# AdaLN modulation matmuls regrouped into column-tiled fp32 sets with a dedicated PSUM bank

A Trainium2 kernel in Tile, reviewed for correctness before it was run.

## The reference

~~~python
import functools
import jax, jax.numpy as jnp
from jax import lax
import numpy as np
D_MODEL = 1024
BATCH = 1
SEQ = 1024
DEPTH = 1
DEC_BATCH = 8
DEC_SEQ = 16
PAST_LEN = 256
CHUNK = 64
D_MIX = D_MODEL
D_ATT = D_MIX // 2
HEAD_DIM = 64
N_HEADS = D_ATT // HEAD_DIM
D_CONV = D_MIX - D_ATT
CONV_WIDTH = 31
CONV_STATE = CONV_WIDTH - 1
D_FF = 2816
Q_BLOCK = 128
N_MOD = 9
EPS = 1e-6
D_IN = 3 * D_ATT + N_HEADS + 2 * D_CONV
kernel_name = "fox_conformer_hybrid_stream_step"
def _rms(x, g):
    xf = x.astype(jnp.float32)
    y = xf * lax.rsqrt(jnp.mean(xf * xf, axis=-1, keepdims=True) + EPS)
    return (y * g.astype(jnp.float32)).astype(x.dtype)
def _layernorm(x, g, b):
    xf = x.astype(jnp.float32)
    mu = jnp.mean(xf, axis=-1, keepdims=True)
    var = jnp.mean(jnp.square(xf - mu), axis=-1, keepdims=True)
    return ((xf - mu) * lax.rsqrt(var + EPS) * g.astype(jnp.float32) + b.astype(jnp.float32)).astype(x.dtype)
def _modulate(x, g, shift, scale):
    return _rms(x, g) * (1 + scale[:, None, :]) + shift[:, None, :]
def _adaln(c, w_ada, b_ada):
    return jnp.split(jax.nn.silu(c) @ w_ada + b_ada, N_MOD, axis=-1)
def _swiglu(h, w_up, w_down):
    a, b = jnp.split(h @ w_up, 2, axis=-1)
    return (jax.nn.silu(a) * b) @ w_down
def _project_in(h, w_in, b_f, g_q, g_k):
    B, T = h.shape[:2]
    z = h @ w_in
    q, k, v, fl, u = jnp.split(z, [D_ATT, 2 * D_ATT, 3 * D_ATT, 3 * D_ATT + N_HEADS], axis=-1)
    q = _rms(q.reshape(B, T, N_HEADS, HEAD_DIM), g_q)
    k = _rms(k.reshape(B, T, N_HEADS, HEAD_DIM), g_k)
    v = v.reshape(B, T, N_HEADS, HEAD_DIM)
    logf = jax.nn.log_sigmoid((fl + b_f).astype(jnp.float32))
    a, gt = jnp.split(u, 2, axis=-1)
    u = a * jax.nn.sigmoid(gt)
    return q, k, v, logf, u
def _fox_attend(q, F_q, k, v, F_k, q_pos, k_pos):
    s = jnp.einsum('bqhd,bkhd->bhqk', q, k, preferred_element_type=jnp.float32) * (HEAD_DIM ** -0.5)
    s = s + (jnp.swapaxes(F_q, 1, 2)[..., :, None] - jnp.swapaxes(F_k, 1, 2)[..., None, :])
    s = jnp.where(k_pos[None, :] <= q_pos[:, None], s, -jnp.inf)
    p = jax.nn.softmax(s, axis=-1)
    return jnp.einsum('bhqk,bkhd->bqhd', p.astype(v.dtype), v)
def _fox_prompt(q, k, v, logf):
    B, T = q.shape[:2]
    F = jnp.cumsum(logf, axis=1)
    nb = T // Q_BLOCK
    qb = q.reshape(B, nb, Q_BLOCK, N_HEADS, HEAD_DIM).swapaxes(0, 1)
    Fb = F.reshape(B, nb, Q_BLOCK, N_HEADS).swapaxes(0, 1)
    k_pos = jnp.arange(T)
    def block(args):
        qi, Fi, i = args
        q_pos = i * Q_BLOCK + jnp.arange(Q_BLOCK)
        return _fox_attend(qi, Fi, k, v, F, q_pos, k_pos)
    o = lax.map(block, (qb, Fb, jnp.arange(nb)))
    return o.swapaxes(0, 1).reshape(B, T, N_HEADS, HEAD_DIM)
def _fox_sample(q, k, v, logf, cache_k, cache_v, cache_logf):
    L, T = cache_k.shape[1], q.shape[1]
    kk = jnp.concatenate([cache_k.astype(k.dtype), k], axis=1)
    vv = jnp.concatenate([cache_v.astype(v.dtype), v], axis=1)
    F = jnp.cumsum(jnp.concatenate([cache_logf.astype(jnp.float32), logf], axis=1), axis=1)
    q_pos = L + jnp.arange(T)
    k_pos = jnp.arange(L + T)
    return _fox_attend(q, F[:, L:], kk, vv, F, q_pos, k_pos)
def _dwconv(u_pad, conv_w, conv_b):
    y = lax.conv_general_dilated(u_pad, conv_w[:, None, :].astype(u_pad.dtype), window_strides=(1,),
                                 padding='VALID', dimension_numbers=('NWC', 'WIO', 'NWC'),
                                 feature_group_count=D_CONV)
    return y + conv_b
def _mix_out(o, u_pad, conv_w, conv_b, conv_ln_g, conv_ln_b, w_out):
    B, T = o.shape[:2]
    y = jax.nn.silu(_layernorm(_dwconv(u_pad, conv_w, conv_b), conv_ln_g, conv_ln_b))
    return jnp.concatenate([o.reshape(B, T, D_ATT), y], axis=-1) @ w_out
def _mixer_prompt(h, w_in, b_f, g_q, g_k, conv_w, conv_b, conv_ln_g, conv_ln_b, w_out):
    q, k, v, logf, u = _project_in(h, w_in, b_f, g_q, g_k)
    o = _fox_prompt(q, k, v, logf)
    u_pad = jnp.concatenate([jnp.zeros((u.shape[0], CONV_STATE, D_CONV), u.dtype), u], axis=1)
    out = _mix_out(o, u_pad, conv_w, conv_b, conv_ln_g, conv_ln_b, w_out)
    return out, (k, v, logf, u_pad[:, -CONV_STATE:])
def _mixer_sample(h, cache_k, cache_v, cache_logf, state_conv, w_in, b_f, g_q, g_k,
                  conv_w, conv_b, conv_ln_g, conv_ln_b, w_out):
    q, k, v, logf, u = _project_in(h, w_in, b_f, g_q, g_k)
    o = _fox_sample(q, k, v, logf, cache_k, cache_v, cache_logf)
    u_pad = jnp.concatenate([state_conv.astype(u.dtype), u], axis=1)
    out = _mix_out(o, u_pad, conv_w, conv_b, conv_ln_g, conv_ln_b, w_out)
    return out, (k, v, logf, u_pad[:, -CONV_STATE:])
def _layer(x, c, mixer_fn, w_ada, b_ada, g_ffn1, w_up1, w_down1, g_mix, g_ffn2, w_up2, w_down2, g_final):
    sh1, sc1, gt1, sh2, sc2, gt2, sh3, sc3, gt3 = _adaln(c, w_ada, b_ada)
    x = x + 0.5 * gt1[:, None, :] * _swiglu(_modulate(x, g_ffn1, sh1, sc1), w_up1, w_down1)
    m, states = mixer_fn(_modulate(x, g_mix, sh2, sc2))
    x = x + gt2[:, None, :] * m
    x = x + 0.5 * gt3[:, None, :] * _swiglu(_modulate(x, g_ffn2, sh3, sc3), w_up2, w_down2)
    return _rms(x, g_final), states
def setup_inputs(seed: int = 0) -> dict:
    key = jax.random.key(seed)
    ks = jax.random.split(key, 32)
    f32 = jnp.float32
    nrm = lambda k, shape, s: jax.random.normal(k, shape, f32) * s
    gain = lambda k, shape: 1.0 + 0.02 * jax.random.normal(k, shape, f32)
    return {
        "x_prompt": nrm(ks[0], (BATCH, SEQ, D_MODEL), 1.0),
        "x_sample": nrm(ks[1], (DEC_BATCH, DEC_SEQ, D_MODEL), 1.0),
        "c_prompt": nrm(ks[2], (BATCH, D_MODEL), 1.0),
        "c_sample": nrm(ks[3], (DEC_BATCH, D_MODEL), 1.0),
        "cache_k": nrm(ks[4], (DEPTH, DEC_BATCH, PAST_LEN, N_HEADS, HEAD_DIM), 1.0),
        "cache_v": nrm(ks[5], (DEPTH, DEC_BATCH, PAST_LEN, N_HEADS, HEAD_DIM), 1.0),
        "cache_logf": jax.nn.log_sigmoid(4.0 + jax.random.normal(ks[6], (DEPTH, DEC_BATCH, PAST_LEN, N_HEADS), f32)),
        "state_conv": nrm(ks[7], (DEPTH, DEC_BATCH, CONV_STATE, D_CONV), 0.5),
        "w_ada": nrm(ks[8], (DEPTH, D_MODEL, N_MOD * D_MODEL), 0.5 * D_MODEL ** -0.5),
        "b_ada": nrm(ks[9], (DEPTH, N_MOD * D_MODEL), 0.02),
        "g_ffn1": gain(ks[10], (DEPTH, D_MODEL)),
        "w_up1": nrm(ks[11], (DEPTH, D_MODEL, 2 * D_FF), D_MODEL ** -0.5),
        "w_down1": nrm(ks[12], (DEPTH, D_FF, D_MODEL), D_FF ** -0.5),
        "g_mix": gain(ks[13], (DEPTH, D_MODEL)),
        "w_in": nrm(ks[14], (DEPTH, D_MODEL, D_IN), D_MODEL ** -0.5),
        "b_f": 2.0 + 4.0 * jax.random.uniform(ks[15], (DEPTH, N_HEADS), f32),
        "g_q": gain(ks[16], (DEPTH, HEAD_DIM)),
        "g_k": gain(ks[17], (DEPTH, HEAD_DIM)),
        "conv_w": nrm(ks[18], (DEPTH, CONV_WIDTH, D_CONV), CONV_WIDTH ** -0.5),
        "conv_b": nrm(ks[19], (DEPTH, D_CONV), 0.02),
        "conv_ln_g": gain(ks[20], (DEPTH, D_CONV)),
        "conv_ln_b": nrm(ks[21], (DEPTH, D_CONV), 0.02),
        "w_out": nrm(ks[22], (DEPTH, D_MIX, D_MODEL), D_MIX ** -0.5),
        "g_ffn2": gain(ks[23], (DEPTH, D_MODEL)),
        "w_up2": nrm(ks[24], (DEPTH, D_MODEL, 2 * D_FF), D_MODEL ** -0.5),
        "w_down2": nrm(ks[25], (DEPTH, D_FF, D_MODEL), D_FF ** -0.5),
        "g_final": gain(ks[26], (DEPTH, D_MODEL)),
    }
def reference(x_prompt, x_sample, c_prompt, c_sample, cache_k, cache_v, cache_logf, state_conv,
              w_ada, b_ada, g_ffn1, w_up1, w_down1, g_mix, w_in, b_f, g_q, g_k,
              conv_w, conv_b, conv_ln_g, conv_ln_b, w_out, g_ffn2, w_up2, w_down2, g_final):
    xp, xs = x_prompt, x_sample
    kp, vp, fp, cp, ksm, vsm, fsm, csm = [], [], [], [], [], [], [], []
    for l in range(DEPTH):
        mix_w = (w_in[l], b_f[l], g_q[l], g_k[l], conv_w[l], conv_b[l], conv_ln_g[l], conv_ln_b[l], w_out[l])
        layer_w = (w_ada[l], b_ada[l], g_ffn1[l], w_up1[l], w_down1[l], g_mix[l],
                   g_ffn2[l], w_up2[l], w_down2[l], g_final[l])
        prompt_mixer = functools.partial(_mixer_prompt, w_in=mix_w[0], b_f=mix_w[1], g_q=mix_w[2], g_k=mix_w[3],
                                         conv_w=mix_w[4], conv_b=mix_w[5], conv_ln_g=mix_w[6],
                                         conv_ln_b=mix_w[7], w_out=mix_w[8])
        sample_mixer = functools.partial(_mixer_sample, cache_k=cache_k[l], cache_v=cache_v[l],
                                         cache_logf=cache_logf[l], state_conv=state_conv[l],
                                         w_in=mix_w[0], b_f=mix_w[1], g_q=mix_w[2], g_k=mix_w[3],
                                         conv_w=mix_w[4], conv_b=mix_w[5], conv_ln_g=mix_w[6],
                                         conv_ln_b=mix_w[7], w_out=mix_w[8])
        xp, (k1, v1, f1, c1) = _layer(xp, c_prompt, prompt_mixer, *layer_w)
        xs, (k2, v2, f2, c2) = _layer(xs, c_sample, sample_mixer, *layer_w)
        kp.append(k1); vp.append(v1); fp.append(f1); cp.append(c1)
        ksm.append(k2); vsm.append(v2); fsm.append(f2); csm.append(c2)
    k_prompt, v_prompt = jnp.stack(kp, 0), jnp.stack(vp, 0)
    logf_prompt, conv_prompt = jnp.stack(fp, 0), jnp.stack(cp, 0)
    k_sample, v_sample = jnp.stack(ksm, 0), jnp.stack(vsm, 0)
    logf_sample, conv_sample = jnp.stack(fsm, 0), jnp.stack(csm, 0)
    return (xp, xs, k_prompt, v_prompt, logf_prompt, conv_prompt, k_sample, v_sample, logf_sample, conv_sample)
_first_inputs = setup_inputs
def setup_inputs(seed=0):
    import zlib
    import numpy as np
    out = dict(_first_inputs(seed))
    spreads = {}
    factors = {'cache_logf': 200.0,
     'g_ffn1': 8.0,
     'g_q': 200.0,
     'g_k': 23.143,
     'conv_b': 8.0,
     'conv_ln_g': 64.0,
     'conv_ln_b': 172.916,
     'g_ffn2': 23.074,
     'g_final': 21.771,
     'cache_k': 4.151,
     'cache_v': 4.262}
    for name, (base, spread) in spreads.items():
        noise = np.random.default_rng([zlib.crc32(name.encode()), seed]).standard_normal(out[name].shape)
        drawn = base * np.exp(spread * noise) if base else spread * noise
        out[name] = __import__('jax').numpy.asarray(drawn.astype(out[name].dtype))
    for name, factor in factors.items():
        out[name] = (out[name] * factor).astype(out[name].dtype)
    return out
_narrow_inputs = setup_inputs
def setup_inputs(seed=0):
    out = dict(_narrow_inputs(seed))
    wider = {'cache_logf': 7.45, 'g_q': 5.98, 'g_k': 3.2, 'g_final': 3.15}
    for name, times in wider.items():
        mean = out[name].mean()
        out[name] = (mean + times * (out[name] - mean)).astype(out[name].dtype)
    return out
_drawn_inputs = setup_inputs
def setup_inputs(seed=0):
    import zlib
    import numpy as np
    out = dict(_drawn_inputs(seed))
    spreads = {}
    factors = {}
    for name, (base, spread) in spreads.items():
        noise = np.random.default_rng([zlib.crc32(name.encode()), seed]).standard_normal(out[name].shape)
        drawn = base * np.exp(spread * noise) if base else spread * noise
        out[name] = __import__('jax').numpy.asarray(drawn.astype(out[name].dtype))
    for name, factor in factors.items():
        out[name] = (out[name] * factor).astype(out[name].dtype)
    return out
~~~

## The kernel before

This version passed the check below.

Parts that the change does not touch are left out, as marked.

~~~python
from contextlib import ExitStack
import concourse.bass as bass
import concourse.tile as tile
from concourse import mybir
from concourse._compat import with_exitstack
from concourse.masks import make_identity
F32 = mybir.dt.float32
F32R = mybir.dt.float32r
BF16 = mybir.dt.bfloat16
AF = mybir.ActivationFunctionType
ALU = mybir.AluOpType
AX = mybir.AxisListType
PSUM = bass.MemoryType.PSUM
DRAM = bass.MemoryType.DRAM
P = 128
D = 1024
KD = D // P
SEQ = 1024
NS = 8
TS = 16
NTOK = SEQ + NS * TS
C = 384
NC3 = NTOK // C
DFF = 2816
NF = DFF // P
H = 8
DH = 64
DA = H * DH
DC = 512
CW = 31
ST = CW - 1
PAST = 256
LK = PAST + TS
EPS = 1e-6
NEG = -1e30
U_OFF = 3 * DA + H
WSL = 4 * 264
@with_exitstack
def trunk_layer(
    ctx: ExitStack,
    tc: tile.TileContext,
    x_prompt, x_sample, c_prompt, c_sample, cache_k, cache_v, cache_logf, state_conv,
    w_ada, b_ada, g_ffn1, w_up1, w_down1, g_mix, w_in, b_f, g_q, g_k,
    conv_w, conv_b, conv_ln_g, conv_ln_b, w_out, g_ffn2, w_up2, w_down2, g_final,
    y_prompt, y_sample, k_prompt, v_prompt, f_prompt, s_prompt,
    k_sample, v_sample, f_sample, s_sample,
):
    nc = tc.nc
    pe, act, dve, pool_e, sp = nc.tensor, nc.scalar, nc.vector, nc.gpsimd, nc.sync
    def open_pool(name, side, bufs=1, **kw):
        m = tc.tile_pool(name=name, bufs=bufs, side=side, reuse_waits="tile", **kw)
        return m, m.__enter__()
    def close_pool(m):
        m.__exit__(None, None, None)
    const = ctx.enter_context(tc.tile_pool(name="const", bufs=1, side="left"))
    xp = ctx.enter_context(tc.tile_pool(name="xp", bufs=1, side="left"))
    tp = ctx.enter_context(tc.tile_pool(name="tp", bufs=4, side="left"))
    dram = ctx.enter_context(tc.tile_pool(name="dram", bufs=1, space=DRAM))
    def tmp(n, name="tmp", p=P):
        t = tp.tile([P, 768], F32, tag="tmp", name=name)
        return t[:p, :n]
    def r32(ap):
        return ap.bitcast(F32)
    pending = []
    def defer(n, f):
        pending.append([n, f])
    def tick():
        for e in pending:
# ... lines 69 to 74 left out
    def flush():
        while pending:
            tick()
    class Stream:
        def __init__(self, blocks):
            self.blocks, self.raw, self.hl = blocks, {}, {}
            self.nd = self.ns = 0
            self.sub = pool_e
        def dma(self, n):
            while self.nd < min(n, self.limit):
                src, a, b = self.blocks[self.nd]
                t = self.pool.tile([P, WSL], F32, tag="raw", name="raw", bufs=3)
                v = t[:, :a * b].rearrange("p (a b) -> p a b", b=b)
                sp.dma_start(v, src)
                self.raw[self.nd] = t[:, :a * b]
                self.nd += 1
        def split(self, n):
            while self.ns < min(n, self.limit):
                self.dma(self.ns + 1)
                _, a, b = self.blocks[self.ns]
                raw = self.raw.pop(self.ns)
                hi = self.pool.tile([P, WSL], F32R, tag="wh", name="wh", bufs=4)
                lo = self.pool.tile([P, WSL], F32R, tag="wl", name="wl", bufs=4)
                act.copy(hi[:, :a * b], raw)
                self.sub.tensor_sub(lo[:, :a * b], raw, r32(hi[:, :a * b]))
                self.hl[self.ns] = tuple(
                    t[:, :a * b].rearrange("p (a b) -> p a b", b=b) for t in (hi, lo)
                )
                self.ns += 1
                self.dma(self.ns + 3)
        def take(self, i):
            self.split(i + 1)
            return self.hl.pop(i)
    def kpn(ap):
        return ap.rearrange("(k p) n -> p k n", p=P)
    def ffn_units():
        u = [("U", 0), ("U", 1)]
        for g in range(NF // 2):
            if 2 * g + 2 < NF:
                u.append(("U", 2 * g + 2))
            u.append(("D", g))
            if 2 * g + 3 < NF:
                u.append(("U", 2 * g + 3))
        return u
    def ffn_blocks(wu, wd):
        out = []
        for kind, i in ffn_units():
            if kind == "U":
                out.append((kpn(wu[:, i * P:(i + 1) * P]), KD, P))
                out.append((kpn(wu[:, DFF + i * P:DFF + (i + 1) * P]), KD, P))
            else:
                for f in (2 * i, 2 * i + 1):
                    out.append((wd[f * P:(f + 1) * P, :].unsqueeze(1), 1, D))
        return out
    QKV = [(1280, 264), (1024, 256), (512, 256), (768, 256), (0, 256), (256, 256)]
    blocks = ffn_blocks(w_up1, w_down1)
    b_u = len(blocks)
    for ct in range(4):
        for half in range(2):
            o = U_OFF + half * DC + ct * P
            blocks.append((kpn(w_in[:, o:o + P]), KD, P))
    b_qkv = len(blocks)
    for c0, n in QKV:
        for kq in range(2):
            blocks.append((kpn(w_in[kq * 512:(kq + 1) * 512, c0:c0 + n]), 4, n))
    b_out = len(blocks)
    for half in range(2):
        for n in range(4):
            blocks.append((kpn(w_out[half * 512:(half + 1) * 512, n * 256:(n + 1) * 256]), 4, 256))
    b_f2 = len(blocks)
    blocks += ffn_blocks(w_up2, w_down2)
    ws = Stream(blocks)
    ident = const.tile([P, P], F32, name="ident")
    identb = const.tile([P, P], BF16, name="identb")
    ones = const.tile([P, P], F32, name="ones")
    onesr = const.tile([P, P], F32R, name="onesr")
    maskd = const.tile([P, P], BF16, name="maskd")
    eps = const.tile([P, 1], F32, name="eps")
    vecs = const.tile([P, 108], F32, name="vecs")
    cw = const.tile([P, 4, CW], F32, name="cw")
    gqc = const.tile([P, 1], F32, name="gqc")
    gkb = const.tile([P, DH], F32, name="gkb")
    bfb = const.tile([P, H], F32, name="bfb")
    mods = const.tile([P, 72, 9], F32, name="mods")
    amod = const.tile([P, 3, KD, 9], F32, name="amod")
    hgate = const.tile([P, 2, KD, 9], F32, name="hgate")
    cst = const.tile([P, KD, 18], F32R, name="cst")
    xt = [xp.tile([P, KD, C], F32, name=f"x{c}") for c in range(NC3)]
    bada = vecs[:, 0:72]
    gnorm = [vecs[:, 72 + 8 * i:80 + 8 * i] for i in range(3)]
    convb, lng, lnb = (vecs[:, 96 + 4 * i:100 + 4 * i] for i in range(3))
    qd = dram.tile([SEQ, DA], F32, name="qd")
    kd = dram.tile([SEQ, DA], F32, name="kd")
    vd = dram.tile([NTOK, DA], F32, name="vd")
    nfd = dram.tile([H, SEQ], F32, name="nfd")
    nfsd = dram.tile([H, NS, LK], F32, name="nfsd")
    mps, ps = open_pool("ps", "left", space=PSUM)
    nb = 8
    def bank(name="b"):
        return ps.tile([P, 512], F32, tag="b", name=name, bufs=nb)
    man = tc.manual_schedule(engines={mybir.EngineType.PE})
    man.__enter__()
    mw, wp = open_pool("w1", "left")
    ws.pool, ws.limit = wp, b_out
    mh, hp = open_pool("h1", "left")
    ma, adp = open_pool("ada", "right")
    mpro, pro = open_pool("pro", "right")
    xrows = [x_prompt[0, i * P:(i + 1) * P, :] for i in range(8)] + [x_sample.rearrange("s t d -> (s t) d")]
    cwide = pro.tile([9, D], F32, tag="cw", name="cwide")
    vrow = pro.tile([80, P], F32, tag="vrow", name="vrow")
    vrow2 = adp.tile([28, P], F32, tag="vrow2", name="vrow2")
    cst32 = pro.tile([P, KD, 9], F32, tag="cst32", name="cst32")
    xin = {}
    def load_x(i):
        xin[i] = pro.tile([P, D], F32, tag="xin", name="xin", bufs=3)
        sp.dma_start(xin[i], xrows[i])
    def load_small():
        for i, v in enumerate((g_mix, g_ffn2)):
            sp.dma_start(vrow2[8 * i:8 + 8 * i, :], v[0].rearrange("(r p) -> r p", p=P))
        for i, v in enumerate((conv_b, conv_ln_g, conv_ln_b)):
            sp.dma_start(vrow2[16 + 4 * i:20 + 4 * i, :], v[0].rearrange("(r p) -> r p", p=P))
        for j in range(2):
            sp.dma_start(gqc[j * DH:(j + 1) * DH, :], g_q.rearrange("o d -> d o"))
        sp.dma_start(gkb, g_k.to_broadcast([P, DH]))
        sp.dma_start(bfb, b_f.to_broadcast([P, H]))
    sp.dma_start(cwide[0:1, :], c_prompt)
    sp.dma_start(cwide[1:9, :], c_sample)
# ... lines 202 to 207 left out
    dve.tensor_copy(onesr, ones)
    dve.memset(eps, EPS)
    dve.tensor_copy(identb, ident)
    pool_e.memset(maskd, 0.0)
    pool_e.affine_select(out=maskd, in_=maskd, pattern=[[-1, P]], compare_op=ALU.is_ge, fill=NEG, base=0, channel_multiplier=1)
    def T(out, in_):
        pe.transpose(out, in_, ident[:in_.shape[0], :in_.shape[0]])
    act.activation(cwide, cwide, AF.Silu)
    pc = bank("pc")
    for k in range(KD):
        T(pc[:, k * 9:(k + 1) * 9], cwide[:, k * P:(k + 1) * P])
    pcv = pc[:, :72].rearrange("p (k s) -> p k s", s=9)
    act.copy(cst[:, :, 0:9], pcv)
    dve.tensor_copy(cst32, pcv)
    dve.tensor_sub(cst[:, :, 9:18], pcv, r32(cst[:, :, 0:9]))
    def place_vec():
        pv = bank("pv")
        T(pv[:, :80], vrow)
        act.copy(vecs[:, :80], pv[:, :80])
    def place_small():
        pv = bank("pv")
        T(pv[:, :28], vrow2)
        act.copy(vecs[:, 80:], pv[:, :28])
        dve.tensor_scalar(gqc, gqc, DH ** -0.5, None, ALU.mult)
    def place_x(i, t):
        c, o = divmod(i, 3)
        for hf in range(2):
            b = bank("xb")
            for k in range(4):
                T(b[:, k * P:(k + 1) * P], t[:, (hf * 4 + k) * P:(hf * 4 + k + 1) * P])
            dst = xt[c][:, hf * 4:hf * 4 + 4, o * P:(o + 1) * P]
            src = b.rearrange("p (k t) -> p k t", t=P)
            if hf or c:
                act.copy(dst, src)
            else:
                dve.tensor_copy(dst, src)
    ADA_ORDER = [2, 0, 3, 1, 4, 5] + list(range(6, 18))
    def finish_mod(j):
        m, ks = j // 2, slice(4 * (j % 2), 4 * (j % 2) + 4)
        sl = mods[:, 4 * j:4 * j + 4, :]
        if m in (1, 4, 7):
            i = m // 3
            dve.scalar_tensor_tensor(
                amod[:, i, ks], sl, 1.0, gnorm[i][:, ks].unsqueeze(2).to_broadcast([P, 4, 9]), ALU.add, ALU.mult)
        elif m in (2, 8):
            dve.tensor_scalar(hgate[:, m // 8, ks], sl, 0.5, None, ALU.mult)
    ada_raw = {}
    KORD = [6, 7, 0, 1, 2, 3, 4, 5]
    def ada_load(n):
        if n < 18 * KD and n not in ada_raw:
            j, k = ADA_ORDER[n // KD], KORD[n % KD]
            t = adp.tile([P, 512], F32, tag="araw", name="araw", bufs=3)
            sp.dma_start(t, w_ada[0, k * P:(k + 1) * P, j * 512:(j + 1) * 512])
            ada_raw[n] = t
    def ada_bulk(g, tag):
        j = ADA_ORDER[g]
        for n in range(g * KD, g * KD + 2):
            ada_load(n)
        t = hp.tile([P, 6, 512], F32, tag=tag, name="abulk")
        sp.dma_start(t, kpn(w_ada[0, :6 * P, j * 512:(j + 1) * 512]))
        for k in range(6):
            ada_raw[g * KD + 2 + k] = t[:, k]
    FULL = 2
    NA = 18 * KD
    ada_q, ada_t, ada_n, ada_p = [], [], [0], [None]
    def ada_split():
        n = ada_n[0]
        ada_n[0] += 1
        if n >= 4 * KD - 2:
            for q in range(max(n, 4 * KD), n + 3):
                ada_load(q)
        raw = ada_raw.pop(n)
        if n < FULL * KD:
            ada_q.append((n, raw, None))
            return
        hi = adp.tile([P, 512], F32R, tag="ahi", name="ahi", bufs=3)
        lo = adp.tile([P, 512], F32R, tag="alo", name="alo", bufs=3)
        act.copy(hi, raw)
        (pool_e if n >= 4 * KD else dve).tensor_sub(lo, raw, r32(hi))
        ada_q.append((n, hi, lo))
    def ada_mm():
        n, hi, lo = ada_q.pop(0)
        j, k = ADA_ORDER[n // KD], KORD[n % KD]
        first, last = n % KD == 0, n % KD == KD - 1
        if first:
            ada_p[0] = bank("pa")
        pa = ada_p[0]
        if lo is None:
            r = 9
            pe.matmul(pa[:r, :], lhsT=cst32[:, k, :], rhs=hi, start=first, stop=last)
        else:
            r = 18
            pe.matmul(pa[:r, :], lhsT=cst[:, k, :], rhs=hi, start=first, stop=False)
            pe.matmul(pa[:r, :], lhsT=cst[:, k, :], rhs=lo, start=False, stop=last)
        if last:
            ev = tmp(512, "ev", r)
            act.copy(ev, pa[:r, :])
            ada_t.append((j, r, ev))
    def ada_tail():
        j, r, ev = ada_t.pop(0)
        pt = bank("pt")
        for i in range(4):
            T(pt[:, i * r:(i + 1) * r], ev[:, i * P:(i + 1) * P])
        ptv = pt[:, :4 * r].rearrange("p (i s) -> p i s", s=r)
        dst = mods[:, 4 * j:4 * j + 4, :]
        dve.tensor_tensor(
            dst, ptv[:, :, 0:9], bada[:, 4 * j:4 * j + 4].unsqueeze(2).to_broadcast([P, 4, 9]), ALU.add)
        if r == 18:
            dve.tensor_tensor(dst, ptv[:, :, 9:18], dst, ALU.add)
        finish_mod(j)
    def ada_step():
        if ada_t:
            ada_tail()
        if ada_n[0] < NA:
            ada_split()
            if len(ada_q) > 2:
                ada_mm()
        elif ada_q:
            ada_mm()
        return ada_n[0] < NA or ada_q or ada_t
    def ada_blocks(n):
        for _ in range(n):
            ada_split()
            if len(ada_q) > 1:
                ada_mm()
    def ada_close():
        while ada_q:
            ada_mm()
        ada_tail()
    def ada_group():
        ada_blocks(KD)
        while ada_q:
            ada_mm()
    def run(gen, n):
        for _ in range(n):
            if next(gen, "end") == "end":
                return False
        return True
    hh, hl = {}, {}
    rstd = {}
    ssq = {}
    def stats_a(c):
        x = xt[c]
        acc = tmp(768, "acc").rearrange("p (k t) -> p k t", t=C)
        act.activation(acc, x[:, 0:2, :], AF.Square)
        for kk in range(1, 4):
            sq = tmp(768, "sq").rearrange("p (k t) -> p k t", t=C)
            act.activation(sq, x[:, 2 * kk:2 * kk + 2, :], AF.Square)
            dve.tensor_tensor(acc, acc, sq, ALU.add)
        s1 = tmp(C, "s1")
        dve.tensor_tensor(s1, acc[:, 0], acc[:, 1], ALU.add)
        ssq[c] = s1
    rdiag = {}
    def stats_b(c):
        b = bank("nb")
        s1 = ssq.pop(c)
        for o in range(3):
            pe.matmul(b[:, o:o + 1], lhsT=s1[:, o * P:(o + 1) * P], rhs=ones[:, 0:1], start=True, stop=True)
        r3 = tp.tile([P, 4], F32, tag="r3", name="r3", bufs=2)[:, :3]
        act.activation(r3, b[:, :3], AF.Sqrt, scale=1.0 / D, bias=eps)
        dve.reciprocal(r3, r3)
        rh = tp.tile([P, C], F32R, tag="rstd", name="rh", bufs=2)
        rl = tp.tile([P, C], F32R, tag="rstd", name="rl", bufs=2)
        for o in range(3):
            sl = slice(o * P, (o + 1) * P)
            act.activation(rh[:, sl], ident, AF.Copy, scale=r3[:, o:o + 1])
            dve.scalar_tensor_tensor(rl[:, sl], ident, r3[:, o:o + 1], r32(rh[:, sl]), ALU.mult, ALU.subtract)
        rdiag[c] = rh, rl
    def stats_c(c):
        b = bank("rb")
        rh, rl = rdiag.pop(c)
        pe.matmul(b[:, :C], lhsT=onesr, rhs=rh, start=True, stop=False)
        pe.matmul(b[:, :C], lhsT=onesr, rhs=rl, start=False, stop=True)
        rstd[c] = b[:, :C]
    def norm_apply(c, i, part=range(4)):
        A = amod[:, i]
        S = mods[:, (3 * i) * 8:(3 * i + 1) * 8, :]
        x, r = xt[c], rstd[c]
        if 0 in part:
            hh[c] = hp.tile([P, KD, C], F32R, tag=f"hh{c}", name=f"hh{c}")
            hl[c] = hp.tile([P, KD, C], F32R, tag=f"hl{c}", name=f"hl{c}")
        n = C if c < 2 else 256
        for k2 in part:
            t = tmp(768, "t").rearrange("p (k t) -> p k t", t=C)
            for k in range(2):
                kt = 2 * k2 + k
                hi, lo = hh[c][:, kt, :n], hl[c][:, kt, :n]
                dve.scalar_tensor_tensor(t[:, k, :n], x[:, kt, :n], A[:, kt, 0:1], r[:, :n], ALU.mult, ALU.mult)
                act.activation(hi, t[:, k, :n], AF.Identity, bias=S[:, kt, 0:1])
                dve.scalar_tensor_tensor(lo, t[:, k, :n], S[:, kt, 0:1], r32(hi), ALU.add, ALU.subtract)
            if c == 2 and k2 % 2:
                ks = slice(2 * k2 - 2, 2 * k2 + 2)
                sh = [P, 4, NS, TS]
                t = tmp(512, "ts")
                t4 = t.rearrange("p (k s t) -> p k s t", k=4, t=TS)
                tk = t.rearrange("p (k t) -> p k t", k=4)
                dve.tensor_tensor(tk, x[:, ks, n:], r[:, n:].unsqueeze(1).to_broadcast([P, 4, P]), ALU.mult)
                dve.tensor_tensor(t4, t4, A[:, ks, 1:9].unsqueeze(3).to_broadcast(sh), ALU.mult)
                dve.tensor_tensor(t4, t4, S[:, ks, 1:9].unsqueeze(3).to_broadcast(sh), ALU.add)
                act.copy(hh[c][:, ks, n:], tk)
                dve.tensor_sub(hl[c][:, ks, n:], tk, r32(hh[c][:, ks, n:]))
    def mm3(out, wk, mv, first, last):
        (wh, wl), (mh_, ml_) = wk, mv
        pe.matmul(out, lhsT=wh, rhs=mh_, start=first, stop=False)
        pe.matmul(out, lhsT=wh, rhs=ml_, start=False, stop=False)
        pe.matmul(out, lhsT=wl, rhs=mh_, start=False, stop=last)
    def residual(c, dt, b, gate):
        xs = xt[c][:, dt, :]
        n = C if c < 2 else 256
        dve.scalar_tensor_tensor(xs[:, :n], b[:, :n], gate[:, dt, 0:1], xs[:, :n], ALU.mult, ALU.add)
        if c == 2:
            t = tmp(P, "rs")
            dve.tensor_tensor(
                t.rearrange("p (s t) -> p s t", t=TS), b[:, 256:C].rearrange("p (s t) -> p s t", t=TS),
                gate[:, dt, 1:9].unsqueeze(2).to_broadcast([P, NS, TS]), ALU.mult)
            dve.tensor_tensor(xs[:, 256:], xs[:, 256:], t, ALU.add)
    def glu_mm(c, w0, w1):
        pa, pb = bank("ua"), bank("ub")
        for b, (wh, wl) in ((pa, w0), (pb, w1)):
            for k in range(KD):
                mm3(b[:, :C], (wh[:, k, :], wl[:, k, :]), (hh[c][:, k, :], hl[c][:, k, :]), k == 0, k == KD - 1)
            tick()
        return pa, pb
    def ffn(base, gate, after, first=None, middle=None):
        gt = {}
        units = ffn_units()
        wts = {}
        def get(ui):
            for i in (base + 2 * ui, base + 2 * ui + 1):
                wts[i] = ws.take(i)
            if units[ui][0] == "U":
                gt[units[ui][1]] = tuple(gp.tile([P, NTOK], F32R, tag=t, name=t, bufs=3) for t in ("gh", "gl"))
        def swiglu(ui, c, pa, pb):
            with tc.high_priority(100):
                sg = tmp(C, "sg")
                act.activation(sg, pa[:, :C], AF.Silu)
                g32 = tmp(C, "g32")
                dve.tensor_tensor(g32, pb[:, :C], sg, ALU.mult)
                cs = slice(c * C, (c + 1) * C)
                gh, gl = gt[units[ui][1]]
                act.copy(gh[:, cs], g32)
                dve.tensor_sub(gl[:, cs], g32, r32(gh[:, cs]))
        def up(ui, c):
            i0 = base + 2 * ui
            swiglu(ui, c, *glu_mm(c, wts[i0], wts[i0 + 1]))
        def down(ui, c, mid=None):
            cs = slice(c * C, (c + 1) * C)
            i = units[ui][1]
            for dt in range(KD):
                b = bank("d")
                for fi in range(2):
                    wh, wl = wts[base + 2 * ui + fi]
# ... lines 460 to 467 left out
        get(0)
        if not first:
            get(1)
        for c in range(NC3):
            if c == 0 and first:
                bs = [bank("ub") for _ in range(4)]
                def part(k, i):
                    wh, wl = wts[base + i]
                    mm3(bs[i][:, :C], (wh[:, k, :], wl[:, k, :]), (hh[c][:, k, :], hl[c][:, k, :]), k == 0, k == KD - 1)
                for ui in range(2):
                    if ui:
                        get(1)
                    first(ui)
                    for k in range(KD // 2):
                        part(k, 2 * ui)
                        part(k, 2 * ui + 1)
                for k in range(KD // 2, KD):
                    first(k)
                    for i in range(4):
                        part(k, i)
                first(KD)
                for ui in range(2):
                    swiglu(ui, c, *bs[2 * ui:2 * ui + 2])
                first(KD + 1)
            else:
                for ui in range(2):
                    up(ui, c)
        n = len(units)
        for ui in range(2, n - 2):
            get(ui)
            ws.split(base + 2 * ui + 4)
            for c in range(NC3):
                (up if units[ui][0] == "U" else down)(ui, c)
        get(n - 2)
        get(n - 1)
        up(n - 2, 0)
        for c in range(NC3):
            if c + 1 < NC3:
                up(n - 2, c + 1)
            if c + 2 == NC3:
                ws.split(base + 2 * n + 2)
            down(n - 1, c, middle)
            after(c)
    ada_bulk(0, "hh1")
    ada_bulk(1, "hl1")
    for i in range(3):
        place_x(i, xin[i])
    stats_a(0)
    ws.limit = 4
    ws.dma(2)
    for i in range(3, 6):
        load_x(i)
    ws.dma(3)
    ada_group()
    place_vec()
    stats_b(0)
    ada_tail()
    ada_group()
    stats_c(0)
    ada_tail()
    ws.split(2)
    ada_bulk(2, "hh2")
    ada_bulk(3, "hl2")
    ws.limit = b_out
    def chain(c, i):
        stats_b(c)
        def f():
            stats_c(c)
            norm_apply(c, i)
        defer(1, f)
    def first(k):
        if k == 0:
            norm_apply(0, 0, (0, 1))
        elif k == 1:
            for i in range(3, 6):
                place_x(i, xin[i])
        elif k == 4:
            ada_blocks(KD + 2)
            ada_tail()
            ada_blocks(KD - 2)
            ada_close()
            norm_apply(0, 0, (2, 3))
            stats_a(1)
        elif k == 5:
            stats_b(1)
        elif k == 6:
            stats_c(1)
            norm_apply(1, 0)
        elif k == 7:
            for i in range(3):
                place_x(6 + i, x2[:, i])
        elif k == KD + 1:
            load_small()
            ada_tick()
            stats_a(2)
            defer(2, lambda: chain(2, 0))
            defer(10, place_small)
    def ada_tick():
        if 5 * KD <= ada_n[0] < 6 * KD + 4:
            ada_step()
        if ada_step():
            defer(1, ada_tick)
    x2 = hp.tile([P, 3, D], F32, tag="hl1", name="x2")
    for i in range(3):
        sp.dma_start(x2[:, i], xrows[6 + i])
    close_pool(mpro)
    mg, gp = open_pool("g1", "right")
    def next_norm(i, lag):
        def f(c):
            stats_a(c)
            defer(lag[c], lambda: chain(c, i))
        return f
    ffn(0, hgate[:, 0], next_norm(1, (1, 2, 4)), first)
    close_pool(mg)
    close_pool(ma)
    close_pool(mps)
    mps, ps = open_pool("ps1", "left", space=PSUM)
    nb = 6
    ws.sub = pool_e
    mu, up_ = open_pool("u", "right")
    u = [up_.tile([P, ST + SEQ + NS * (ST + TS)], F32, tag=f"u{ct}", name=f"u{ct}") for ct in range(4)]
    acc = [up_.tile([P, NTOK], F32, tag=f"acc{ct}", name=f"acc{ct}") for ct in range(4)]
    usv = [t[:, ST + SEQ:].rearrange("p (s t) -> p s t", t=ST + TS) for t in u]
    mask_s = up_.tile([TS, H, TS], BF16, name="mask_s")
    sel = up_.tile([40, H, TS], F32, name="sel")
    qts = up_.tile([P, 4, P], F32, name="qts")
    kts = up_.tile([P, 4, P], F32, name="kts")
    pool_e.memset(mask_s, 0.0)
    pool_e.affine_select(out=mask_s, in_=mask_s, pattern=[[0, H], [1, TS]], compare_op=ALU.is_ge, fill=NEG, base=0, channel_multiplier=-1)
    pool_e.memset(sel, 0.0)
    pool_e.memset(sel[0:8], 1.0)
    pool_e.affine_select(out=sel[0:8], in_=sel[0:8], pattern=[[-1, H], [0, TS]], compare_op=ALU.is_equal, fill=0.0, base=0, channel_multiplier=1)
    for ct in range(4):
        pool_e.memset(u[ct][:, 0:ST], 0.0)
    for half in range(2):
        sp.dma_start(acc[half][:4 * ST, :DC], state_conv[0, half * 4:(half + 1) * 4].rearrange("s t c -> (s t) c"))
    cwrow = acc[2][:CW, :DC]
    sp.dma_start(cwrow, conv_w[0])
    def place_taps():
        b = bank("cwT")
        for ct in range(4):
            T(b[:, CW * ct:CW * (ct + 1)], cwrow[:, ct * P:(ct + 1) * P])
        act.copy(cw, b[:, :4 * CW].rearrange("p (c j) -> p c j", j=CW))
    def old_states(half):
        st = acc[half][:4 * ST, :DC]
        b = bank("stb")
        for ct in range(4):
            T(b[:, ct * 120:(ct + 1) * 120], st[:, ct * P:(ct + 1) * P])
        for ct in range(4):
            act.copy(usv[ct][:, half * 4:half * 4 + 4, 0:ST],
                     b[:, ct * 120:(ct + 1) * 120].rearrange("p (s t) -> p s t", t=ST))
    defer(9, lambda: old_states(0))
    defer(6, lambda: old_states(1))
    defer(7, place_taps)
    sp.dma_start(s_sample[0, :, 0:ST - TS, :], state_conv[0, :, TS:ST, :])
    def conv_taps():
        for ct in range(4):
            av = acc[ct][:, SEQ:].rearrange("p (s t) -> p s t", t=TS)
            cv = ps.tile([P, SEQ], F32, tag="cv", name="cv", bufs=1)
            for j in range(CW):
                w = cw[:, ct, j:j + 1]
                u0, u1 = u[ct][:, j:j + SEQ], usv[ct][:, :, j:j + TS]
                if j == 0:
                    dve.tensor_scalar(cv, u0, w, convb[:, ct:ct + 1], ALU.mult, ALU.add)
                    dve.tensor_scalar(av, u1, w, convb[:, ct:ct + 1], ALU.mult, ALU.add)
                else:
                    dve.scalar_tensor_tensor(cv if j < CW - 1 else acc[ct][:, :SEQ], u0, w, cv, ALU.mult, ALU.add)
                    dve.scalar_tensor_tensor(av, u1, w, av, ALU.mult, ALU.add)
                yield
    conv = conv_taps()
    def glu(ct, c, w0, w1):
        pa, pb = glu_mm(c, w0, w1)
        sg = tmp(C, "sg")
        act.activation(sg, pb[:, :C], AF.Sigmoid)
        n = C if c < 2 else 256
        dve.tensor_tensor(u[ct][:, ST + c * C:ST + c * C + n], pa[:, :n], sg[:, :n], ALU.mult)
        if c == 2:
            dve.tensor_tensor(
                usv[ct][:, :, ST:], pa[:, 256:C].rearrange("p (s t) -> p s t", t=TS),
                sg[:, 256:].rearrange("p (s t) -> p s t", t=TS), ALU.mult)
    uw = [[ws.take(b_u + 2 * ct + i) for i in range(2)] for ct in range(2)]
# ... lines 649 to 657 left out
    def conv_states():
        t2 = tmp(DC, "us2")
        for ct in range(4):
            act.copy(t2[:, ct * P:(ct + 1) * P].rearrange("p (s t) -> p s t", t=TS), usv[ct][:, :, ST:])
        defer(2, lambda: conv_states_out(t2))
    def conv_states_out(t2):
        b = bank("cs")
        for ct in range(4):
            T(b[:ST, ct * P:(ct + 1) * P], u[ct][:, SEQ:SEQ + ST])
        t = tmp(DC, "cst", ST)
        act.copy(t, b[:ST, :])
        sp.dma_start(s_prompt[0, 0], t)
        b = bank("cs2")
        for ct in range(4):
            T(b[:, ct * P:(ct + 1) * P], t2[:, ct * P:(ct + 1) * P])
        t = tmp(DC, "cst2")
        act.copy(t, b)
        for s in range(NS):
            sp.dma_start(s_sample[0, s, ST - TS:, :], t[s * TS:(s + 1) * TS, :])
    flw = up_.tile([P, P], F32, tag="fl", name="fl")
    fl = flw[:, :9 * H].rearrange("p (a b) -> p a b", b=H)
    lf = up_.tile([P, 9, H], F32, tag="lf", name="lf")
    kflat = k_prompt[0, 0].rearrange("t h d -> t (h d)"), k_sample[0].rearrange("s t h d -> (s t) (h d)")
    vflat = v_prompt[0, 0].rearrange("t h d -> t (h d)"), v_sample[0].rearrange("s t h d -> (s t) (h d)")
    def out_rows(flat, tt):
        return flat[0][tt * P:(tt + 1) * P] if tt < 8 else flat[1]
    def log_sigmoid():
        sh = [P, 72]
        x = fl.rearrange("p a b -> p (a b)")
        ezq = tmp(216, "ezq")
        e, z, q = (ezq[:, 72 * i:72 * i + 72] for i in range(3))
        act.activation(e, x, AF.Abs)
        act.activation(e, e, AF.Exp, scale=-1.0)
        dve.tensor_scalar(z, e, 2.0, None, ALU.add)
        dve.reciprocal(z, z)
        dve.tensor_tensor(z, z, e, ALU.mult)
        dve.tensor_tensor(e, z, z, ALU.mult)
        dve.tensor_scalar(q, e, 1.0 / 17, 1.0 / 15, ALU.mult, ALU.add)
        for d in (13, 11, 9, 7, 5, 3, 1):
            dve.tensor_tensor(q, q, e, ALU.mult)
            dve.tensor_scalar(q, q, 1.0 / d, None, ALU.add)
        dve.scalar_tensor_tensor(q, z, 2.0, q, ALU.mult, ALU.mult)
        dve.scalar_tensor_tensor(lf.rearrange("p a b -> p (a b)"), x, 0.0, q, ALU.min, ALU.subtract)
        sp.dma_start(f_prompt[0, 0].rearrange("(i p) h -> p i h", p=P), lf[:, 0:8, :])
        sp.dma_start(f_sample[0].rearrange("s t h -> (s t) h"), lf[:, 8, :])
    cl = up_.tile([P, PAST // P * NS * H], F32, tag="cl", name="cl")
# ... lines 704 to 706 left out
    def cumulate():
        one_row = ones[0:H, 0:1]
        prev = 0.0
        for hf in range(2):
            b = bank("lfT")
            for i in range(4):
                T(b[:H, i * P:(i + 1) * P], lf[:, hf * 4 + i, :])
            t = tmp(512, "nf", H)
            dve.tensor_tensor_scan(t, one_row.to_broadcast([H, 512]), b[:H, :], prev, ALU.mult, ALU.subtract)
            sp.dma_start(nfd[:, hf * 512:(hf + 1) * 512], t)
# ... lines 717 to 720 left out
        fn = up_.tile([H, P], F32, tag="fl", name="fn")
# ... lines 722 to 750 left out
    for cb, (c0, n) in enumerate(QKV):
# ... lines 752 to 754 left out
        for tt in [8] + list(range(8)):
# ... lines 756 to 773 left out
            else:
                sq = up_.tile([P, DH], F32, tag="sq", name="sq", bufs=1)
                rr = up_.tile([P, 4], F32, tag="rr", name="rr", bufs=3)
# ... lines 777 to 804 left out
    def ln_gen():
# ... lines 806 to 848 left out
        for ct in range(4):
# ... lines 850 to 854 left out
            th = up_.tile([P, NTOK], F32R, tag=f"u{ct}", name=f"yh{ct}")
            tl = up_.tile([P, NTOK], F32R, tag=f"acc{ct}", name=f"yl{ct}")
# ... lines 857 to 867 left out
    oth = op_.tile([P, 4, NTOK], F32R, name="oth")
    otl = op_.tile([P, 4, NTOK], F32R, name="otl")
    mps2, ps2 = open_pool("ps2", "left", space=PSUM)
    def bank2(name="b2", tag="b", bufs=3):
        return ps2.tile([P, 512], F32, tag=tag, name=name, bufs=bufs)
    mat, ap_ = open_pool("at", "left")
    room = [up_.tile([P, 1416], F32, tag=f"u{i}", name=f"room{i}") for i in range(4)]
# ... lines 875 to 878 left out
    KT = room[2][:, :4 * LK].rearrange("p (a t) -> p a t", a=4)
# ... lines 880 to 922 left out
    def s_b(s):
# ... lines 924 to 929 left out
        st = ap_.tile([P, 4], F32, tag="st", name="sst", bufs=6)
# ... lines 931 to 965 left out
    def a_load(p):
        ts = []
        for nm, src in (("qp", qd), ("kp", kd), ("vp", vd)):
            t = ap_.tile([P, 8, P], F32, tag=nm, name=nm)
# ... lines 970 to 974 left out
    kl_t = [ap_.tile([P, SEQ], F32R, tag=f"kl{i}", name=f"kl{i}") for i in range(2)]
# ... lines 976 to 983 left out
    def k_part(h, hf):
        qp, kp, vp, cols = heads(h)
        if hf == 0:
            Qs[h] = ap_.tile([P, SEQ], F32R, tag="Qs", name="Qs", bufs=2)
            Kh[h] = ap_.tile([P, SEQ], F32R, tag="Kh", name="Kh", bufs=2)
# ... lines 989 to 1003 left out
    def v_part(h):
        qp, kp, vp, cols = heads(h)
        Vs[h] = ap_.tile([P, 8, P], F32R, tag="Vs", name="Vs", bufs=2)
# ... lines 1007 to 1014 left out
    po2 = ps2.tile([P, 512], F32, tag="o", name="po2", bufs=1)
    s2 = {}
    def scores(h, i):
        j = i // 2
        nk = (i + 1) * P
        if j > 1 or i % 2 == 0:
            s2[0] = ps2.tile([P, 1024], F32, tag="s", name="s", bufs=2)
# ... lines 1022 to 1032 left out
        t = ap_.tile([P, nk], F32, tag=f"T{i}", name=f"T{i}")
        st = ap_.tile([P, 4], F32, tag="st", name="st", bufs=6)
# ... lines 1035 to 1039 left out
    def turn(h, j, kt2):
# ... lines 1041 to 1052 left out
        ph = ap_.tile([P, 512], F32R, tag="ph", name="ph", bufs=3)
        pl = ap_.tile([P, 512], F32R, tag="pl", name="pl", bufs=3)
# ... lines 1055 to 1066 left out
    def out(h, j, po):
        rows = slice(h % 2 * DH, (h % 2 + 1) * DH)
        t = tp.tile([P, C], F32, tag="rstd", name="ol", bufs=2)[:, :256]
        act.copy(t[:DH], po[DH:])
        o = ap_.tile([P, 256], F32, tag="o32", name="o32", bufs=2)
# ... lines 1072 to 1078 left out
    JORD = (0, 2, 1, 3)
    stages = [(h, j) for h in range(H) for j in JORD]
    LAG, PVL = 2, 2
    WEAVE = "SBXBSBYB"
    PREP = {1: 1, 2: 1, 3: 2}
# ... lines 1084 to 1087 left out
    for n in range(len(stages) + LAG):
        q = {k: [] for k in "SBXY"}
        if n < len(stages):
            h, j = stages[n]
            if n % 4 == 0:
                nfb[h] = ap_.tile([P, SEQ], F32, tag="nfb", name="nfb", bufs=1)
# ... lines 1094 to 1159 left out
    gfb = gp.tile([P, D], F32, tag="gfb", name="gfb")
    yrows = [y_prompt[0, i * P:(i + 1) * P, :] for i in range(8)] + [y_sample.rearrange("s t d -> (s t) d")]
    def final(c, step):
        if step == 0:
            fin[c] = [(gp.tile([P, 4], F32, tag="fst", name="fst", bufs=3), []) for _ in range(3)]
# ... lines 1165 to 1174 left out
        for o in range(3):
# ... lines 1176 to 1180 left out
            for hf in range(2):
                y = gp.tile([P, 512], F32, tag="yo", name="yo", bufs=6)
# ... lines 1183 to 1198 left out
_INS = [
# ... lines 1200 to 1203 left out
_OUTS = [
# ... lines 1205 to 1207 left out
def kernel(**inputs):
# ... lines 1209 to 1214 left out
    for name in _INS:
        a = _np.ascontiguousarray(inputs[name])
        arrays[f"in_{name}_dram"] = a
        ap = nc.dram_tensor(f"in_{name}_dram", a.shape, F32, kind="ExternalInput").ap()
# ... lines 1219 to 1221 left out
    for i, shape in enumerate(_OUTS):
        args.append(nc.dram_tensor(f"out_{i}_dram", shape, F32, kind="ExternalOutput").ap())
# ... lines 1224 to 1228 left out
~~~

## The change

The modulation vectors for all nine conditioning rows are computed from `w_ada` in six sets of two or four 512-column groups, instead of eighteen separate groups. Each group of a set writes its own 32-partition strip of one PSUM bank. The stationary operand is the fp32 SiLU activation zero-padded to 32 columns, so the float32r high/low splits of `w_ada` go away. One copy and four transposes then serve a whole set. Later sets are spread over the FFN's ticks, with wider and fewer weight loads.

~~~diff
--- before.py
+++ after.py
@@ -157,9 +157,8 @@
     bfb = const.tile([P, H], F32, name="bfb")
     mods = const.tile([P, 72, 9], F32, name="mods")
     amod = const.tile([P, 3, KD, 9], F32, name="amod")
     hgate = const.tile([P, 2, KD, 9], F32, name="hgate")
-    cst = const.tile([P, KD, 18], F32R, name="cst")
     xt = [xp.tile([P, KD, C], F32, name=f"x{c}") for c in range(NC3)]
     bada = vecs[:, 0:72]
     gnorm = [vecs[:, 72 + 8 * i:80 + 8 * i] for i in range(3)]
     convb, lng, lnb = (vecs[:, 96 + 4 * i:100 + 4 * i] for i in range(3))
@@ -168,9 +167,9 @@
     vd = dram.tile([NTOK, DA], F32, name="vd")
     nfd = dram.tile([H, SEQ], F32, name="nfd")
     nfsd = dram.tile([H, NS, LK], F32, name="nfsd")
     mps, ps = open_pool("ps", "left", space=PSUM)
-    nb = 8
+    nb = 7
     def bank(name="b"):
         return ps.tile([P, 512], F32, tag="b", name=name, bufs=nb)
     man = tc.manual_schedule(engines={mybir.EngineType.PE})
     man.__enter__()
@@ -178,13 +177,13 @@
     ws.pool, ws.limit = wp, b_out
     mh, hp = open_pool("h1", "left")
     ma, adp = open_pool("ada", "right")
     mpro, pro = open_pool("pro", "right")
+    cst32 = adp.tile([P, KD, 32], F32, tag="cst32", name="cst32")
     xrows = [x_prompt[0, i * P:(i + 1) * P, :] for i in range(8)] + [x_sample.rearrange("s t d -> (s t) d")]
     cwide = pro.tile([9, D], F32, tag="cw", name="cwide")
     vrow = pro.tile([80, P], F32, tag="vrow", name="vrow")
     vrow2 = adp.tile([28, P], F32, tag="vrow2", name="vrow2")
-    cst32 = pro.tile([P, KD, 9], F32, tag="cst32", name="cst32")
     xin = {}
     def load_x(i):
         xin[i] = pro.tile([P, D], F32, tag="xin", name="xin", bufs=3)
         sp.dma_start(xin[i], xrows[i])
@@ -216,11 +215,10 @@
     pc = bank("pc")
     for k in range(KD):
         T(pc[:, k * 9:(k + 1) * 9], cwide[:, k * P:(k + 1) * P])
     pcv = pc[:, :72].rearrange("p (k s) -> p k s", s=9)
-    act.copy(cst[:, :, 0:9], pcv)
-    dve.tensor_copy(cst32, pcv)
-    dve.tensor_sub(cst[:, :, 9:18], pcv, r32(cst[:, :, 0:9]))
+    dve.memset(cst32, 0.0)
+    dve.tensor_copy(cst32[:, :, 0:9], pcv)
     def place_vec():
         pv = bank("pv")
         T(pv[:, :80], vrow)
         act.copy(vecs[:, :80], pv[:, :80])
@@ -240,9 +238,11 @@
             if hf or c:
                 act.copy(dst, src)
             else:
                 dve.tensor_copy(dst, src)
-    ADA_ORDER = [2, 0, 3, 1, 4, 5] + list(range(6, 18))
+    SETS = [[2, 0], [3, 1], [4, 5]] + [list(range(j, j + 4)) for j in range(6, 18, 4)]
+    KORD = [6, 7, 0, 1, 2, 3, 4, 5]
+    STEPS = [(s, k) for s in range(len(SETS)) for k in KORD]
     def finish_mod(j):
         m, ks = j // 2, slice(4 * (j % 2), 4 * (j % 2) + 4)
         sl = mods[:, 4 * j:4 * j + 4, :]
         if m in (1, 4, 7):
@@ -251,93 +251,63 @@
                 amod[:, i, ks], sl, 1.0, gnorm[i][:, ks].unsqueeze(2).to_broadcast([P, 4, 9]), ALU.add, ALU.mult)
         elif m in (2, 8):
             dve.tensor_scalar(hgate[:, m // 8, ks], sl, 0.5, None, ALU.mult)
     ada_raw = {}
-    KORD = [6, 7, 0, 1, 2, 3, 4, 5]
     def ada_load(n):
-        if n < 18 * KD and n not in ada_raw:
-            j, k = ADA_ORDER[n // KD], KORD[n % KD]
-            t = adp.tile([P, 512], F32, tag="araw", name="araw", bufs=3)
-            sp.dma_start(t, w_ada[0, k * P:(k + 1) * P, j * 512:(j + 1) * 512])
-            ada_raw[n] = t
-    def ada_bulk(g, tag):
-        j = ADA_ORDER[g]
+        if n >= len(STEPS) or n in ada_raw:
+            return
+        g, k = STEPS[n]
+        js = SETS[g]
+        t = adp.tile([P, 2048], F32, tag="araw", name="araw", bufs=2)
+        rows = w_ada[0, k * P:(k + 1) * P]
+        if js == list(range(js[0], js[0] + len(js))):
+            sp.dma_start(t[:, :512 * len(js)], rows[:, 512 * js[0]:512 * (js[-1] + 1)])
+        else:
+            for i, j in enumerate(js):
+                sp.dma_start(t[:, 512 * i:512 * (i + 1)], rows[:, 512 * j:512 * (j + 1)])
+        ada_raw[n] = [t[:, 512 * i:512 * (i + 1)] for i in range(len(js))]
+    def ada_bulk(g, tags):
         for n in range(g * KD, g * KD + 2):
             ada_load(n)
-        t = hp.tile([P, 6, 512], F32, tag=tag, name="abulk")
-        sp.dma_start(t, kpn(w_ada[0, :6 * P, j * 512:(j + 1) * 512]))
+        ts = []
+        for j, tag in zip(SETS[g], tags):
+            t = hp.tile([P, 6, 512], F32, tag=tag, name="abulk")
+            sp.dma_start(t, kpn(w_ada[0, :6 * P, j * 512:(j + 1) * 512]))
+            ts.append(t)
         for k in range(6):
-            ada_raw[g * KD + 2 + k] = t[:, k]
-    FULL = 2
-    NA = 18 * KD
-    ada_q, ada_t, ada_n, ada_p = [], [], [0], [None]
-    def ada_split():
+            ada_raw[g * KD + 2 + k] = [t[:, k] for t in ts]
+    ada_n, ada_p, ada_ev = [0], [None], []
+    def ada_mm():
         n = ada_n[0]
         ada_n[0] += 1
-        if n >= 4 * KD - 2:
-            for q in range(max(n, 4 * KD), n + 3):
-                ada_load(q)
-        raw = ada_raw.pop(n)
-        if n < FULL * KD:
-            ada_q.append((n, raw, None))
-            return
-        hi = adp.tile([P, 512], F32R, tag="ahi", name="ahi", bufs=3)
-        lo = adp.tile([P, 512], F32R, tag="alo", name="alo", bufs=3)
-        act.copy(hi, raw)
-        (pool_e if n >= 4 * KD else dve).tensor_sub(lo, raw, r32(hi))
-        ada_q.append((n, hi, lo))
-    def ada_mm():
-        n, hi, lo = ada_q.pop(0)
-        j, k = ADA_ORDER[n // KD], KORD[n % KD]
+        g, k = STEPS[n]
+        js = SETS[g]
         first, last = n % KD == 0, n % KD == KD - 1
         if first:
-            ada_p[0] = bank("pa")
+            ada_p[0] = ps.tile([P, 512], F32, tag="pa", name="pa", bufs=1)
         pa = ada_p[0]
-        if lo is None:
-            r = 9
-            pe.matmul(pa[:r, :], lhsT=cst32[:, k, :], rhs=hi, start=first, stop=last)
-        else:
-            r = 18
-            pe.matmul(pa[:r, :], lhsT=cst[:, k, :], rhs=hi, start=first, stop=False)
-            pe.matmul(pa[:r, :], lhsT=cst[:, k, :], rhs=lo, start=False, stop=last)
+        for i, raw in enumerate(ada_raw.pop(n)):
+            pe.matmul(pa[32 * i:32 * i + 32, :], lhsT=cst32[:, k, :], rhs=raw, start=first, stop=last)
+        if n >= 2 * KD - 2:
+            ada_load(n + 2)
         if last:
-            ev = tmp(512, "ev", r)
-            act.copy(ev, pa[:r, :])
-            ada_t.append((j, r, ev))
+            ev = tmp(512, "ev", 32 * len(js))
+            act.copy(ev, pa[:32 * len(js), :])
+            ada_ev.append((js, ev))
     def ada_tail():
-        j, r, ev = ada_t.pop(0)
+        js, ev = ada_ev.pop(0)
+        r = 32 * len(js)
         pt = bank("pt")
         for i in range(4):
             T(pt[:, i * r:(i + 1) * r], ev[:, i * P:(i + 1) * P])
-        ptv = pt[:, :4 * r].rearrange("p (i s) -> p i s", s=r)
-        dst = mods[:, 4 * j:4 * j + 4, :]
-        dve.tensor_tensor(
-            dst, ptv[:, :, 0:9], bada[:, 4 * j:4 * j + 4].unsqueeze(2).to_broadcast([P, 4, 9]), ALU.add)
-        if r == 18:
-            dve.tensor_tensor(dst, ptv[:, :, 9:18], dst, ALU.add)
-        finish_mod(j)
-    def ada_step():
-        if ada_t:
-            ada_tail()
-        if ada_n[0] < NA:
-            ada_split()
-            if len(ada_q) > 2:
-                ada_mm()
-        elif ada_q:
-            ada_mm()
-        return ada_n[0] < NA or ada_q or ada_t
-    def ada_blocks(n):
-        for _ in range(n):
-            ada_split()
-            if len(ada_q) > 1:
-                ada_mm()
-    def ada_close():
-        while ada_q:
-            ada_mm()
-        ada_tail()
+        for i, j in enumerate(js):
+            ptv = pt[:, :4 * r].rearrange("p (i s) -> p i s", s=r)[:, :, 32 * i:32 * i + 9]
+            dve.tensor_tensor(
+                mods[:, 4 * j:4 * j + 4, :], ptv, bada[:, 4 * j:4 * j + 4].unsqueeze(2).to_broadcast([P, 4, 9]),
+                ALU.add)
+            finish_mod(j)
     def ada_group():
-        ada_blocks(KD)
-        while ada_q:
+        for _ in range(KD):
             ada_mm()
     def run(gen, n):
         for _ in range(n):
             if next(gen, "end") == "end":
@@ -507,28 +477,27 @@
             if c + 2 == NC3:
                 ws.split(base + 2 * n + 2)
             down(n - 1, c, middle)
             after(c)
-    ada_bulk(0, "hh1")
-    ada_bulk(1, "hl1")
+    ada_bulk(0, ("hh1", "hl1"))
     for i in range(3):
         place_x(i, xin[i])
     stats_a(0)
     ws.limit = 4
     ws.dma(2)
     for i in range(3, 6):
         load_x(i)
     ws.dma(3)
-    ada_group()
+    for _ in range(2):
+        ada_mm()
     place_vec()
     stats_b(0)
-    ada_tail()
-    ada_group()
+    for _ in range(6):
+        ada_mm()
     stats_c(0)
     ada_tail()
     ws.split(2)
-    ada_bulk(2, "hh2")
-    ada_bulk(3, "hl2")
+    ada_bulk(1, ("hh2", "hl2"))
     ws.limit = b_out
     def chain(c, i):
         stats_b(c)
         def f():
@@ -541,12 +510,10 @@
         elif k == 1:
             for i in range(3, 6):
                 place_x(i, xin[i])
         elif k == 4:
-            ada_blocks(KD + 2)
+            ada_group()
             ada_tail()
-            ada_blocks(KD - 2)
-            ada_close()
             norm_apply(0, 0, (2, 3))
             stats_a(1)
         elif k == 5:
             stats_b(1)
@@ -562,11 +529,14 @@
             stats_a(2)
             defer(2, lambda: chain(2, 0))
             defer(10, place_small)
     def ada_tick():
-        if 5 * KD <= ada_n[0] < 6 * KD + 4:
-            ada_step()
-        if ada_step():
+        if ada_ev:
+            ada_tail()
+        if ada_n[0] < len(STEPS):
+            ada_mm()
+            defer(1 if ada_n[0] < 3 * KD or ada_n[0] % KD == 0 else 4, ada_tick)
+        elif ada_ev:
             defer(1, ada_tick)
     x2 = hp.tile([P, 3, D], F32, tag="hl1", name="x2")
     for i in range(3):
         sp.dma_start(x2[:, i], xrows[6 + i])
~~~

## The check

The check is the build for the chip, then a run in the instruction-level simulator with its race detector on. The run must end, and the outputs must be finite and agree with the reference within bounds. The ways it can end:

A. it passes
B. a data race: two accesses to the same memory (SBUF, PSUM or DRAM) that nothing orders, a PSUM bank conflict among them
C. a semaphore race: a wait that different increments can meet, or an increment or clear that is not ordered with a wait and can change what the wait sees
D. deadlock or hang: instructions wait on each other for ever, whether the build finds the cycle, the simulator stops, or the run times out
E. NaN or inf turns up in an output or on the way
F. wrong values: finite, but they differ from the reference by more than the check allows
G. a read of memory that was never written or still holds another tile's data, or an access out of bounds
H. the build refuses the kernel: no space, an operand or instruction that the hardware rules do not allow, or a check of the builder such as low-precision accumulation
I. the chip stops the program with an error

## The review, before the run

**PSUM strips and accumulation bits.** `pe.matmul(pa[32 * i:32 * i + 32, :], lhsT=cst32[:, k, :], rhs=raw, start=first, stop=last)` keeps up to four groups open in one bank. Each writes exactly one 32-partition quadrant. The Trainium skill's PSUM page says a starting matmul clears bits only over bank × written quadrants, so strip 1's start does not touch strip 0. Padding to 32 columns is what makes each strip a full quadrant.

**Place of least trust.** The strip at `i = 3` writes PSUM partitions 96–127 with plain fp32 operands and gives no explicit tile position. The TensorE page of the Trainium skill lists 96 as a legal column start and reports a 4×4 packing. If the builder's own derivation of the position stopped at 64, or rejected fp32 column tiles, the build would refuse the kernel. Nothing shown says so. The operands are F32, not F32R, which avoids the forced full column group.

**Bank count.** Tag `b` has 7 slots and `pa` has 1, which makes 8. The peak of open `b` tiles in program order is at `first(4)`: `rb` for chunk 0, four `bs` and one `pt`, which is 6. At `first(5)` it is four `bs` plus `nb`; at `first(6)`, four `bs` plus `rb`. The `xb` tiles of `first(7)` are evacuated without later PE work. Seven slots suffice.

**Single `pa` buffer.** A set's last step emits `act.copy(ev, ...)`. The next set's first matmul follows in PE order, after `ada_tail`. Slot release therefore depends only on earlier work.

**`araw`, 2 slots.** Steps 0, 1 and 8, 9 are loaded by `ada_bulk`; the rest of sets 0 and 1 comes from the `abulk` tiles. From n = 14, `ada_load(n + 2)` is emitted after step n's matmuls. Step 16 reuses a slot whose matmuls (step 8 or 9) are already emitted, and every step up to 47 is loaded before its `pop`.

**`hh1`/`hl1`/`hh2`/`hl2`.** An `abulk` tile is 6·512 = 3072 words, equal to `KD*C`. Set 0 is finished before `x2` takes `hl1`. Set 1 is consumed at `first(4)`, before chunk 2's norm takes `hh2`/`hl2`.

**Order of modulation values.**
- Sets [2, 0] and [3, 1] supply the scale and shift halves that the two `norm_apply(0, 0, ...)` calls read.
- `ada_tick` starts at n = 16. Step 23 lands on tick 7, and `hgate` for j = 4, 5 on tick 8.
- After `first(KD + 1)` there are 8 ticks in chunks 1 and 2, and 6 more in U2, before D0. The first `residual` therefore follows the write.
- `place_small` runs at tick 10. The first tail needing `gnorm[1]` is at tick 37.
- With a spacing of 4 ticks, the last step is at tick 94 and its tail at 95. The up units alone give 128 ticks, so all sets finish before `close_pool(ma)` and `close_pool(mps)`.

**`tmp` slots.** `ev` stays open for at most one tick in the steady phase. Together with `s1`, `sg` and `g32` this does not exceed 4.

**Uninitialised data.** `dve.memset(cst32, 0.0)` precedes the copy of 9 columns, so all rows of `pa[:32 * len(js)]` are written and finite. Two-group sets read only the first 1024 columns of `araw`.

**Layout.** With r = 64 or 128, the four transposes fill at most 512 columns of `pt`. The slice `32 * i:32 * i + 9` of each block is group i's nine rows, and `mods[:, 4 * j:4 * j + 4, :]` matches it.

**Space.** The `ada` pool goes from about 18.5 KiB to 17.5 KiB per partition, and `const` also shrinks. `cst32` moved to `adp` because it outlives `pro`.

**Numerics.** Plain fp32 products replace the split ones, so precision does not fall.

**Removed names.** No shown line still uses `cst`, `ada_split`, `ada_q` or `ada_close`.

Chances: A 70%, B 2%, C 1%, D 6%, E 1%, F 4%, G 3%, H 12%, I 1%.

Forecast: A

## The result

The version passed the check. It also gave the right result on a Trainium2 chip.

## Which parts matter

Each of these was run through the same check:

- the change without its part at lines 161 to 172 (from `cst = const.tile([P, KD, 18], F32R, name="cst")`) of the kernel before: was refused by the build ("ValueError: Not enough space for pool "ps" with 18 kb per partition, max_allocated=0 in MemoryType.PSUM. There was 8 banks left /   Pool allocated at kernel.py:52 /   line 1196, in kernel: trunk_layer(tc, *args)")

## Why

**PSUM budget.** The change gives the modulation sums their own bank, `ps.tile([P, 512], F32, tag="pa", name="pa", bufs=1)`, and lowers `nb = 8` to `nb = 7`. Seven plus one is the eight banks of the pool. The run without the part that holds this line decides it: the build refused pool "ps" at 18 kb per partition, which is nine banks of 2 KiB, with "8 banks left". The same part also removes `cst`, but the message names only PSUM.

**Seven slots in use.** By reading, one stretch as tight as `first(4)` is `first(6)` to `first(7)`.
- The four `bs` tiles are open, and `rb` of chunk 1 is read by `norm_apply(1, 0)`.
- The new `hl1` tile written there shares its slot with `x2`, which `place_x(6 + i, x2[:, i])` still reads at `first(7)`. The later `lo` writes, in code order ahead of those transposes, wait for them.
- Four plus one leaves two slots for the `xb` tiles. Their evacuation is `act.copy`, because `c` is 2, and needs no later matmul.

The build and the run ended, so no cycle arose. How many slots fewer would still work was not run.

**Open groups in one bank.** `pe.matmul(pa[32 * i:32 * i + 32, :], ..., start=first, stop=last)` interleaves two or four groups over the eight K steps. The PSUM page of the Trainium skill states that a starting matmul clears the written-bits of the bank only in the 32-partition quadrants it writes. Each strip is one whole quadrant, so no start touches another's bits. Packing strips at a pitch of 9 or 16 rows would put two groups in one quadrant, where they are no longer independent: a start clears the bits of the whole quadrant, and any write sets its columns' bits there. Their outputs would also start off the column positions 0, 32, 64 and 96. That was not run.

**Padding.** `act.copy(ev, pa[:32 * len(js), :])` reads all 32 rows of a strip, of which nine matter. `dve.memset(cst32, 0.0)` before `dve.tensor_copy(cst32[:, :, 0:9], pcv)` makes the other 23 finite zeros. Without it the first of these matmuls would read columns of `cst32` that were never written (not run).

**Weight slots.** `araw` has two buffers. Steps 0, 1, 8 and 9 come from `ada_bulk`, and the other twelve steps of the first two sets from `abulk`. From n = 14, `ada_load(n + 2)` stands after step n's matmuls. Step 16 reuses the slot of step 8, whose matmuls were emitted earlier. Starting this at n = 16 would make `ada_raw.pop(16)` fail while the kernel is traced (not run).

**Order of use.** `ada_tick` starts with step 16. Counting one tick per `glu_mm` half, step 23 falls on tick 7 and its tail on tick 8. Chunks 1 and 2 of the first two units give eight ticks and U2 six more before D0, so `hgate` for j = 4, 5 is written before the first `residual`. `place_small` at tick 10 precedes the tail at tick 37 that needs `gnorm[1]`. The last tail is near tick 95 of at least 128. The body of `tick` is left out, so these counts assume that `defer(n, f)` runs `f` on the n-th tick after it; a different rule would add up over the repeated deferrals.

**Layout.** With r = 64 or 128, four transposes fill at most the 512 columns of `pt`. The slice `32 * i:32 * i + 9` picks strip i's nine rows. The passing values confirm the mapping.

**Not settled.** Only one part was left out in a run. No run isolates the strip width, the memset, the load threshold or the tick spacing; those rest on reading and on the passing result.

## On a chip

A simulator pass leaves open whether silicon keeps the written-bits of four interleaved fp32 groups in one bank apart; the PSUM page reports groups in different quadrants of one bank as independent on trn2, without naming this case. The run on the Trainium2 chip gave the right result, which closes it for this kernel.

## The review in hindsight

The forecast was right, and two steps carried it. "Tag `b` has 7 slots and `pa` has 1, which makes 8" is what the run with that part left out confirms: nine banks are refused. "Each writes exactly one 32-partition quadrant" is the right ground for the interleaved starts.

The place of least trust, the strip at partition 96, turned out legal for both the builder and the chip.

One gap is real. The bank count treats `first(6)` as "four `bs` plus `rb`" and then passes over `first(7)` by saying its tiles are evacuated without later PE work. It did not notice that the `hl1` written by `norm_apply(1, 0)` waits for `x2`, read at `first(7)`. Four plus one plus the one `xb` tile being filled is again six, the peak the review gave for `first(4)`, so its figure and its conclusion stand; a second `xb` tile in flight uses the seventh slot.

## What to carry to other kernels

When a tile gets its own PSUM tag, add up all tags times their buffers again, in banks: one bank over eight and the build refuses the pool. When several accumulation groups are open in one bank at once, check that no two of them touch the same 32-partition quadrant, and that any padding of the stationary operand was written before the matmuls read it. When a shared tag loses a slot, count the peak with tiles whose readers wait on a later instruction still held.
